# A change to a kernel

A Trainium2 kernel in raw Bass. Each change is traced through the code before it is run; then its result is given, and at the end why.

## The inputs

From the reference program:

~~~python
D_MODEL = 1024
BATCH = 1
SEQ = 256
DEPTH = 2
DEC_BATCH = 8
DEC_SEQ = 4
PAST_LEN = 2048
PAGE_SIZE = 128
MIX_WIDTH = D_MODEL
CONV_WIDTH = MIX_WIDTH // 2
CONV_K = 3
DN_HEADS = 4
DN_HEAD_DIM = (MIX_WIDTH - CONV_WIDTH) // DN_HEADS
DN_WIDTH = DN_HEADS * DN_HEAD_DIM
DN_CONV_K = 4
DN_CHUNK = 64
D_FF = 2816
N_EXPERTS = 8
TOP_K = 2
D_EXPERT = D_FF // 2
N_DENSE = (DEPTH + 1) // 2
N_MOE = DEPTH // 2
DEEPNORM_ALPHA = (2.0 * DEPTH) ** 0.25
DEEPNORM_BETA = (8.0 * DEPTH) ** -0.25
LN_EPS = 1e-5
RMS_EPS = 1e-6
OFF_CB = 0
OFF_CC = OFF_CB + CONV_WIDTH
OFF_CH = OFF_CC + CONV_WIDTH
OFF_QKV = OFF_CH + CONV_WIDTH
OFF_Z = OFF_QKV + 3 * DN_WIDTH
OFF_BETA = OFF_Z + DN_WIDTH
OFF_A = OFF_BETA + DN_HEADS
P_TOTAL = OFF_A + DN_HEADS
kernel_name = 'hymba_conv_gdn_deepnorm_adaln_step'
F32 = jnp.float32
_drawn_inputs = setup_inputs
def setup_inputs(seed: int = 0) -> dict:
    key = jax.random.key(seed)
    ks = jax.random.split(key, 32)
    nrm = jax.random.normal
    d = D_MODEL
    dt = jnp.exp(jax.random.uniform(ks[10], (DEPTH, DN_HEADS), F32, np.log(1e-3), np.log(1e-1)))
    return {
        'x_prompt': nrm(ks[0], (BATCH, SEQ, d), F32),
        'x_sample': nrm(ks[1], (DEC_BATCH, DEC_SEQ, d), F32),
        'state_conv': nrm(ks[2], (DEPTH, DEC_BATCH, CONV_K - 1, CONV_WIDTH), F32),
        'state_dn_conv': nrm(ks[3], (DEPTH, DEC_BATCH, DN_CONV_K - 1, 3 * DN_WIDTH), F32),
        'state_dn': 0.1 * nrm(ks[4], (DEPTH, DEC_BATCH, DN_HEADS, DN_HEAD_DIM, DN_HEAD_DIM), F32),
        'c_prompt': nrm(ks[5], (BATCH, d), F32),
        'c_sample': nrm(ks[6], (DEC_BATCH, d), F32),
        'w_in': nrm(ks[7], (DEPTH, d, P_TOTAL), F32) * d ** -0.5,
        'conv_w': nrm(ks[8], (DEPTH, CONV_K, CONV_WIDTH), F32) * CONV_K ** -0.5,
        'dn_conv_w': nrm(ks[9], (DEPTH, DN_CONV_K, 3 * DN_WIDTH), F32) * DN_CONV_K ** -0.5,
        'a_log': jnp.log(jax.random.uniform(ks[11], (DEPTH, DN_HEADS), F32, 1.0, 16.0)),
        'dt_bias': dt + jnp.log(-jnp.expm1(-dt)),
        'dn_norm_w': 1.0 + 0.02 * nrm(ks[12], (DEPTH, DN_HEAD_DIM), F32),
        'w_out': nrm(ks[13], (DEPTH, MIX_WIDTH, d), F32) * MIX_WIDTH ** -0.5 * DEEPNORM_BETA,
        'w_ada': nrm(ks[14], (DEPTH, d, 6 * d), F32) * d ** -0.5 * 0.2,
        'b_ada': 0.02 * nrm(ks[15], (DEPTH, 6 * d), F32),
        'ln_g': 1.0 + 0.02 * nrm(ks[16], (DEPTH, 2, d), F32),
        'ln_b': 0.02 * nrm(ks[17], (DEPTH, 2, d), F32),
        'w_ff_gate': nrm(ks[18], (N_DENSE, d, D_FF), F32) * d ** -0.5,
        'w_ff_up': nrm(ks[19], (N_DENSE, d, D_FF), F32) * d ** -0.5,
        'w_ff_down': nrm(ks[20], (N_DENSE, D_FF, d), F32) * D_FF ** -0.5 * DEEPNORM_BETA,
        'w_router': nrm(ks[21], (N_MOE, d, N_EXPERTS), F32) * d ** -0.5,
        'b_router': 0.01 * nrm(ks[22], (N_MOE, N_EXPERTS), F32),
        'w_exp_gate': nrm(ks[23], (N_MOE, N_EXPERTS, d, D_EXPERT), F32) * d ** -0.5,
        'w_exp_up': nrm(ks[24], (N_MOE, N_EXPERTS, d, D_EXPERT), F32) * d ** -0.5,
        'w_exp_down': nrm(ks[25], (N_MOE, N_EXPERTS, D_EXPERT, d), F32) * D_EXPERT ** -0.5 * DEEPNORM_BETA,
    }
def setup_inputs(seed=0):
    import zlib
    import numpy as np
    out = dict(_drawn_inputs(seed))
    spreads = {}
    factors = {'dn_norm_w': 7.359, 'b_router': 4.078}
    for name, (base, spread) in spreads.items():
        noise = np.random.default_rng([zlib.crc32(name.encode()), seed]).standard_normal(out[name].shape)
        drawn = base * np.exp(spread * noise) if base else spread * noise
        out[name] = jnp.asarray(drawn.astype(out[name].dtype))
    for name, factor in factors.items():
        out[name] = (out[name] * factor).astype(out[name].dtype)
    return out
~~~

## The kernel

This version passes the check below. Parts that the changes do not touch are left out, as marked.

~~~python
from contextlib import ExitStack
import concourse.bass as bass
from concourse import mybir
F32 = mybir.dt.float32
F32R = mybir.dt.float32r
ALU = mybir.AluOpType
ACT = mybir.ActivationFunctionType
AX_X = mybir.AxisListType.X
P = 128
D = 1024
KT = D // P
NP_ = 256
# ... lines 13 to 15 left out
N = NP_ + NS
# ... lines 17 to 29 left out
NE = 8
DX = FF // 2
XT = DX // P
# ... lines 33 to 42 left out
W_IN = [('k', 8), ('k', 9), ('q', 6), ('q', 7), ('v', 10), ('v', 11),
# ... lines 44 to 49 left out
UNIT = 32
MOVING = 2 * N // UNIT - 1
NSLOT = (NE + MOVING) * UNIT
TT = 96
NTT = N // TT
SETS = 7
PER = P // UNIT
assert NE + MOVING == PER * (SETS - 1) + 1
# ... lines 58 to 60 left out
XS += [('down', h, k) for h in range(2) for k in range(XT)]
NX = len(XS)
LASTK = {'gate': KT - 1, 'up': KT - 1, 'down': XT - 1}
DOWN0 = XS.index(('down', 0, 0))
DOWN1 = XS.index(('down', 1, 0))
# ... lines 66 to 68 left out
def width(s):
    return WIDTH[XS[s][1]] if XS[s][0] != 'down' else 512
def set_of(j):
    return NE // PER + j // PER
# ... lines 73 to 79 stand in the diff
for _x in range(6):
    AT7[DOWN0 + 3 + _x // 3, 2 * (_x % 3)] = ('rest', _x % 3, _x // 3)
for _h in range(2):
    for _x in range(2):
        AT7[(DOWN0 + 5, DOWN1 + 6)[_h], 2 * _x] = ('gate', _h, _x)
for _c in range(3):
    AT7[DOWN1 + 2 + _c, 0] = ('out', _c)
IN7 = [('iota',)] + [AT7[_at] for _at in sorted(AT7)]
UG_CUT = (0, NSLOT // 2, NSLOT)
NUG = 2 * KT
ROWS = [min(P, N - c * P) for c in range(3)]
# ... lines 91 to 337 left out
        elif s[0] in ('pt', 'wo') and s[3] == 0:
# ... lines 339 to 413 left out
def rep(ap, at, n):
    a = ap.unsqueeze(at)
    shape = list(a.shape)
    shape[at] = n
    return a.broadcast_to(shape)
def program(nc, ins, outs, steps=None):
    steps = STEPS if steps is None else steps
    with ExitStack() as ctx:
# ... lines 422 to 424 left out
        def S(name):
            if name not in sems:
                sems[name] = ctx.enter_context(nc.semaphore(name))
            return sems[name]
        bank = [ctx.enter_context(nc.psum_tensor(f"bank{i}", [P, 512], F32)) for i in range(8)]
        full = [S(f"bank_full{i}") for i in range(8)]
        read = [S(f"bank_read{i}") for i in range(8)]
# ... lines 432 to 446 left out
        ident = sb("ident", [P, P])
        ones = sb("ones", [P, P])
        tri = sb("tri", [P, P])
# ... lines 450 to 472 left out
        base = nc.sbuf_base
        base = (base + 63) // 64 * 64
# ... lines 475 to 543 left out
        X = nc.alloc_sbuf_tensor_at("X", [P, NU, P], F32, offset=hi_at)
# ... lines 545 to 574 left out
        def at_m(name, off, shape, dt=F32):
            n = 1
            for x in shape[1:]:
                n *= x
            assert mask_at + 4 * (off + n) <= limit, (name, mask_at + 4 * (off + n) - limit)
            return nc.alloc_sbuf_tensor_at(name, shape, dt, offset=mask_at + 4 * off)
# ... lines 581 to 585 left out
        assert 4 * 512 * (MOVING - 1) == 4 * BLK * 2 * SPLIT and 2 * RING == RAW
        SGX = nc.alloc_sbuf_tensor_at("SGX", [P, SETS - 1, 512], F32, offset=uh_at)
        SGU = nc.alloc_sbuf_tensor_at("SGU", [P, P], F32, offset=uh_at + 4 * (SETS - 1) * 512)
        ZO = nc.alloc_sbuf_tensor_at("ZO", [P, 3, D], F32, offset=uh_at)
# ... lines 590 to 598 stand in the diff
        YL = at_m("YL", o + SETS * 512, [P, SETS, 512], F32R); o += 2 * SETS * 512
# ... lines 600 to 606 stand in the diff
        GSL = at_m("GSL", o, [P, SETS]); o += 8
# ... lines 608 to 613 stand in the diff
        PR = at_m("PR", o, [TT, NTT, NE]); o += NTT * NE
        EQ = at_m("EQ", o, [TT, NTT, NE]); o += NTT * NE
        SELP = at_m("SELP", o, [TT, 2 * NTT + 1, NE]); o += (2 * NTT + 1) * NE
        SEL = SELP[:, NTT:2 * NTT, :]
# ... lines 618 to 622 left out
        G12 = at_m("G12", o, [TT, 2 * NTT]); o += 8
# ... lines 624 to 627 left out
        AHEAD = at_m("AHEAD", o, [TT, NE]); o += NE
        ENDS = at_m("ENDS", o, [TT, NE]); o += NE
        SHIFT = at_m("SHIFT", o, [TT, NE]); o += NE
        FIRST = at_m("FIRST", o, [TT, NE]); o += NE
# ... lines 632 to 637 stand in the diff
        def weights(s, j):
            if j < NE:
                return XW[:, s % RING, j, 0:width(s)]
            return CPU[:, 0:width(s)] if j == NE + MOVING - 1 else CP[:, j - NE, 0:width(s)]
# ... lines 642 to 656 left out
        def _(sp):
# ... lines 658 to 670 left out
            def step(s, i, base):
# ... lines 672 to 674 left out
                if k == 'start':
                    for c in range(3):
                        rows = min(P, N - c * P)
                        src = ins['x_prompt'][0, c * P:(c + 1) * P, :] if c < 2 else \
                            ins['x_sample'].rearrange("s t d -> (s t) d")
                        sp.dma_start(XIN[0:rows, c, :], src).then_inc(S("x_loaded"), 16)
# ... lines 681 to 746 left out
                elif k == 'moe':
                    w_of = {'gate': ins['w_exp_gate'], 'up': ins['w_exp_up'], 'down': ins['w_exp_down']}
                    for s_, (kind, c, k_) in enumerate(XS):
# ... lines 750 to 762 left out
                        if s_ == RING:
                            sp.dma_start(GLB[:, 0, :], ins['ln_g'][l, 1:2, :].broadcast_to([P, D])).then_inc(S("p_loaded"), 16)
                            sp.dma_start(GLB[:, 1, :], ins['ln_b'][l, 1:2, :].broadcast_to([P, D])).then_inc(S("p_loaded"), 16)
# ... lines 766 to 769 left out
            def then(ins_):
                count[0] += 1
                ins_.then_inc(S("pool_step"), 1)
                pool.wait_ge(S("pool_step"), count[0])
# ... lines 774 to 851 left out
        def _(pe):
# ... lines 853 to 912 left out
            def step(s, i, base):
# ... lines 914 to 916 left out
                if k == 'start':
                    pe.wait_ge(S("ident_made"), 1)
                    pe.wait_ge(S("x_loaded"), 48)
                    for d in range(KT):
                        for c in range(3):
                            rows = min(P, N - c * P)
# ... lines 923 to 925 left out
                elif k == 'params':
# ... lines 927 to 932 left out
                    pe.matmul(bank[1][:, 0:16], ones[0:1, :], ROW[0:1, :], start=True, stop=True).then_inc(full[1], 1)
# ... lines 934 to 1018 left out
                elif k == 'wo':
# ... lines 1020 to 1027 left out
                    elif t == 0:
                        wh = hi[half_of(x)][:, :].rearrange("p (k n) -> p k n", k=KT)
                        wl = lo[half_of(x)][:, :].rearrange("p (k n) -> p k n", k=KT)
                        for ds in [W_LOW[0:6]] + [(d,) for d in W_LOW[6:]]:
                            for y in range(2):
                                if y == 1 and ds[0] == W_LOW[0]:
                                    fill(base, 1)
                                for d in ds:
                                    if y == 0:
                                        pe.wait_ge(S("w_split"), KT * l + W_LOW.index(d) + 1)
# ... lines 1038 to 1055 left out
                elif k == 'gc':
# ... lines 1057 to 1063 left out
                    for b, u0, n_ in ((3, 0, 4), (6, 4, 4), (7, 8, 1)):
                        fill(base, b)
                        pe.matmul(bank[b][:, 0:n_ * P], ones[:, :], GU[:, u0:u0 + n_, :], start=True, stop=True).then_inc(full[b], 1)
# ... lines 1067 to 1204 left out
                elif k == 'c2':
# ... lines 1206 to 1218 left out
                    pe.matmul(bank[3][:, 0:P], WQ[:, 1, :], ident[:, :], start=False, stop=True).then_inc(full[3], 1)
# ... lines 1220 to 1310 left out
                elif k == 'moe':
                    fill(base, 7)
                    pe.matmul(bank[7][0:TT, P:2 * P], ones[:, 0:TT], tri[:, :], start=True, stop=True).then_inc(full[7], 1)
# ... lines 1314 to 1347 left out
                    pe.wait_ge(S("router_dve"), ROUTER_DVE.index("sel_made") + 1)
# ... lines 1349 to 1358 left out
                    for v in range(NUG):
                        d, c0, c1 = v % KT, UG_CUT[v // KT], UG_CUT[v // KT + 1]
                        if v == 0:
# ... lines 1362 to 1365 left out
                            pe.wait_ge(S("onehot_made"), 1)
                        elif v == KT:
                            pe.wait_ge(S("onehot_made"), 2)
# ... lines 1369 to 1401 left out
                    def unit_set(s_, t):
# ... lines 1403 to 1405 left out
                        for q in range(PER if t < SETS - 1 else width(s_) // P):
                            if t < SETS - 1:
                                u = PER * t + q
                                to, w_ = bank[t][UNIT * q:UNIT * q + UNIT, 0:width(s_)], weights(s_, u)
                            else:
                                u = PER * t
                                to, w_ = bank[t][UNIT * q:UNIT * q + UNIT, 0:P], weights(s_, u)[:, q * P:q * P + P]
# ... lines 1413 to 1436 stand in the diff
                        n_f = WIDTH[c] // P
                        if t == SETS - 1:
                            n_ = UNIT * n_f
                            return pe.transpose(bank[7][:, 0:n_], SGU[0:n_, :], ident[0:n_, 0:n_])
                        for f in range(n_f):
                            mm = pe.transpose(bank[7][:, f * P:f * P + P], SGX[:, t, f * P:f * P + P], ident[:, :])
                        return mm
                    def turn_x(c, h):
                        for j in range(4):
                            mm = pe.transpose(bank[7][0:ROWS[c], j * P:j * P + P], xT[:, 4 * h + j, c * P:c * P + ROWS[c]], ident[:, :])
                        return mm
                    def gate_rows(h, x):
                        for j in range(4):
                            g_ = mod[:, l, 5 * KT + 4 * h + j, :]
                            who = g_[:, 0:1].broadcast_to([P, P]) if x == 0 else GSEQ[:, 4 * h + j, :]
                            mm = pe.matmul(bank[7][0:(P, NS)[x], j * P:j * P + P], who, ident[:, :], start=True, stop=True)
                        return mm
                    def scatter(b, c, t):
                        v = slice(c * P, c * P + ROWS[c])
                        pe.matmul(bank[b][0:ROWS[c], :], ST[:, t, v], YH[:, t, :], start=(t == 0), stop=False)
                        return pe.matmul(bank[b][0:ROWS[c], :], ST[:, t, v], YL[:, t, :], start=False, stop=(t == SETS - 1))
# ... lines 1458 to 1462 left out
                    for s_ in range(NX):
                        for t in range(SETS):
                            unit_set(s_, t)
# ... lines 1466 to 1475 stand in the diff
                                    mm = turn_x(*of)
                                elif what == 'gate':
                                    mm = gate_rows(*of)
                                else:
                                    mm = out(*of)
                                mm.then_inc(full[7], 1)
                    pe.wait_ge(read[7], base[7] + len(IN7))
# ... lines 1483 to 1490 left out
        def _(act):
# ... lines 1492 to 1519 left out
            def step(s, i, base):
# ... lines 1521 to 1523 left out
                if k == 'start':
                    act.wait_ge(S("c_loaded"), 32)
                    act.activation(CSI[:, :], CIN[:, :], ACT.Silu).then_inc(S("c_silu"), 1)
                    for d in range(1, KT, 2):
                        got(base, d)
                        act.copy(xT[:, d, :], bank[d][:, 0:N]).then_inc(read[d], 1)
# ... lines 1530 to 1533 left out
                elif k == 'ada':
                    if ada_ends(l, s[2]):
# ... lines 1536 to 1538 left out
                        act.copy(adas[:, :], bank[4][:, :]).then_inc(read[4], 1)
                elif k == 'nu':
# ... lines 1541 to 1543 left out
                    if which == 2:
                        act.wait_ge(full[7], base[7] + 1)
                        act.copy(IOTA[:, 0:P], bank[7][0:TT, P:2 * P]).then_inc(read[7], 1)
# ... lines 1547 to 1572 left out
                elif k == 'ba':
                    got(base, 7)
                    act.copy(pb[:, 0:N - NS], bank[7][:, 0:NP_])
                    act.copy(pb[:, NP_:NP_ + P].rearrange("p (h t) -> p h t", h=H), rep(bank[7][:, NP_:N], 1, H)).then_inc(read[7], 1)
# ... lines 1577 to 1622 left out
                elif k == 'pt':
                    t = s[3]
                    b = t
                    if k == 'pt':
                        what, blk_ = W_IN[s[2]]
# ... lines 1628 to 1640 left out
                        elif what == 'c':
                            got(base, b)
                            act.wait_ge(read[t], base[t])
                            act.copy(CTM[:, t, :], bank[b][:, 0:N]).then_inc(read[b], 1)
# ... lines 1645 to 1678 left out
                elif k == 'st_out':
                    q = s[2]
                    got(base, 5)
                    act.copy(NST2[:, :] if q == 2 else NST[:, q * 512:q * 512 + 512], bank[5][0:27, :]).then_inc(read[5], 1)
# ... lines 1683 to 1700 left out
                elif k == 'mt':
                    for q, b in enumerate((2, 3, 6)):
# ... lines 1703 to 1705 left out
                        act.copy(MT[:, us, :], bank[b][:, 0:w_]).then_inc(read[b], 1)
                elif k == 'wt':
# ... lines 1708 to 1711 left out
                    act.copy(WM[:, :, :, 0:NT], bank[3][:, 0:P].rearrange("p (h q t) -> p h q t", h=H, q=NSEQ)).then_inc(read[3], 1)
                elif k == 'c0':
                    got(base, 7)
                    act.copy(OT[:, :, 0:P], bank[7][:, :].rearrange("p (h t) -> p h t", h=H)).then_inc(read[7], 1)
                elif k == 'c2':
                    got(base, 7)
                    act.copy(OT[:, :, P:NP_], bank[7][:, :].rearrange("p (h t) -> p h t", h=H)).then_inc(read[7], 1)
# ... lines 1719 to 1729 left out
                elif k == 'cs_out':
                    got(base, 6)
                    act.copy(NSC[:, :], bank[6][0:18, :]).then_inc(read[6], 1)
# ... lines 1733 to 1789 left out
                elif k == 'moe':
                    act.wait_ge(S("router_pe"), ROUTER_PE.index("logits_made") + 1)
                    act.copy(pb[:, 0:N], bank[6][:, 0:N]).then_inc(S("logits_copied"), 1)
                    def ut_hi(x):
                        act.wait_ge(S("ut_full"), x + 1)
                        v = slice(x // NTT * 512, x // NTT * 512 + 512)
                        act.copy(UTH[:, x % NTT, v], bank[x][0:TT, :]).then_inc(S("uth_made"), 1)
                    for x in range(3):
                        ut_hi(x)
                    act.wait_ge(S("router_dve"), ROUTER_DVE.index("logits_shifted") + 1)
# ... lines 1800 to 1806 left out
                    def copy(s_, j):
                        act.copy(weights(s_, NE + j).unsqueeze(1),
                                 XW[:, s_ % RING, bass.ds(unit[j], 1), 0:width(s_)]).then_inc(S("act_copied"), 1)
                    for v in range(0, NUG, 2):
                        act.wait_ge(S("ug_full"), v + 1)
                        c0, c1 = UG_CUT[v // KT], UG_CUT[v // KT + 1]
                        act.copy(UG[:, v % KT, c0:c1], bank[v % 6][:, 0:c1 - c0]).then_inc(S("ug_read_act"), 1)
# ... lines 1814 to 1819 left out
                        if v // 2 < len(ACT_COPIES):
                            copy(0, ACT_COPIES[v // 2])
                    def read7(what):
                        act.wait_ge(full[7], base[7] + IN7.index(what) + 1)
                    for s_ in range(NX):
                        kind, c, k_ = XS[s_]
                        w_ = width(s_)
                        for t in range(SETS):
                            if k_ == LASTK[kind] and kind == 'gate':
                                act.wait_ge(S("x_set"), SETS * s_ + t + 1)
                                dst, src = (SGX[:, t, 0:w_], bank[t][:, 0:w_]) if t < SETS - 1 else \
                                    (SGU[0:w_ // PER, :], bank[t][0:w_ // PER, 0:P])
                                act.activation(dst, src, ACT.Silu).then_inc(S("gate_read"), 1)
# ... lines 1833 to 1838 stand in the diff
                                    act.activation(YH[:, t, :], ZT[:, :], ACT.Copy).then_inc(S("yh_made"), 1)
                            js = [j for j in ACT_COPIES if set_of(j) == t]
                            if js and s_ + 1 < NX:
                                act.wait_ge(S("x_set"), SETS * s_ + t + 1)
                                x_loaded(act, s_ + 1, 0)
                                x_loaded(act, s_ + 1, 1)
                                for j in js:
                                    copy(s_ + 1, j)
                            if (s_, t) not in AT7:
                                continue
# ... lines 1849 to 1855 stand in the diff
                                n_f = WIDTH[x] // P
                                n_ = P if y < SETS - 1 else UNIT
                                act.copy(HX[:, 4 * x:4 * x + n_f, y * P:y * P + n_],
                                         bank[7][:, 0:n_f * n_].rearrange("p (f w) -> p f w", f=n_f)).then_inc(read[7], 1)
                                act.wait_ge(read[7], base[7] + IN7.index(AT7[s_, t]) + 1)
                                act.nop().then_inc(S("h_turned"), 1)
                            elif what == 'rest':
                                read7(AT7[s_, t])
                                x, h = of
                                act.copy(ZO[0:ROWS[x], x, 512 * h:512 * h + 512], bank[7][0:ROWS[x], :]).then_inc(read[7], 1)
                            elif what == 'gate':
                                read7(AT7[s_, t])
                                n_ = (P, NS)[of[1]]
                                act.copy(GT[0:n_, of[1], :], bank[7][0:n_, :]).then_inc(read[7], 1)
# ... lines 1870 to 1884 left out
        def _(dve):
            count = [0]
            count_u = [0]
            def then(ins_):
                count[0] += 1
                ins_.then_inc(S("dve_step"), 1)
                dve.wait_ge(S("dve_step"), count[0])
# ... lines 1892 to 1904 left out
            def centre(q):
                v = xT[:, 2 * q:2 * q + 2, :]
                dve.tensor_tensor(v, v, rep(LNM[:, :], 1, 2), ALU.subtract).then_inc(S("norm_dve"), 1)
            def make_u(U, fac, add, q, wide=True):
# ... lines 1909 to 1911 left out
                dve.tensor_tensor(v, xs, rep(fac[:, d, 1:], 3, NT), ALU.mult).then_inc(S("u_scaled"), 1)
# ... lines 1913 to 1917 left out
                dve.tensor_tensor(v, v, rep(add[:, d, 1:], 3, NT), ALU.add).then_inc(S("u_made"), 1)
# ... lines 1919 to 1929 left out
            def u_low(l, q):
                dve.wait_ge(S("uh_made"), QTR * l + q + 1)
                v = slice(2 * q, 2 * q + 2)
                dve.tensor_tensor(UL[:, v, :], U32[:, v, :], UH[:, v, :].bitcast(F32), ALU.subtract).then_inc(S("u_split"), 1)
            def w_low(l, d, x):
                dve.wait_ge(S("w_hi"), KT * l + W_HI.index(d) + 1)
                dve.tensor_tensor(WIL[:, d, :], x, WIH[:, d, :].bitcast(F32), ALU.subtract).then_inc(S("w_split"), 1)
            def low(n, m, r, b):
# ... lines 1938 to 1940 left out
                dve.tensor_tensor(lo[s_][:, 0:cols], raw[:, (n + b) % RAW, 0:cols],
                                  hi[s_][:, 0:cols].bitcast(F32), ALU.subtract).then_inc(S("lo_made"), 1)
# ... lines 1943 to 1947 left out
            def step(s, i, base):
# ... lines 1949 to 2022 left out
                elif k in ('pt', 'wo'):
# ... lines 2024 to 2041 left out
                    else:
                        what, blk_ = W_IN[s[2]]
# ... lines 2044 to 2147 left out
                elif k == 'ul':
                    dve.wait_ge(S("u_hi_made"), 2 * l + 2)
                    dve.wait_ge(full[1], TILE_FULL[l, 6, 1])
                    for h in range(2):
                        dve.tensor_tensor(UL[:, 4 * h:4 * h + 4, :], UM[:, 4 * h:4 * h + 4, :], UH2[h][:, :, :].bitcast(F32),
                                          ALU.subtract).then_inc(S("u_low_made"), 1)
                elif k == 'ts':
# ... lines 2155 to 2158 left out
                    dve.tensor_tensor(part(lo_x[slot][:, :]), part(raw[:, slot, :]), home[HOMES[j]][:, :, :].bitcast(F32),
                                      ALU.subtract).then_inc(S("tile_split"), 1)
# ... lines 2161 to 2190 left out
                elif k == 'tm':
# ... lines 2192 to 2195 left out
                    dve.tensor_tensor(TTm[:, :, :], rep(ident[:, :], 1, NU), TTm[:, :, :], ALU.subtract).then_inc(S("t_made"), 1)
# ... lines 2197 to 2200 left out
                elif k == 'Y' and s[3] == 'C':
                    got(base, 5)
                    dve.tensor_tensor(TTm[:, DEC, :], TTm[:, DEC, :], bank[5][:, 0:P], ALU.subtract).then_inc(read[5], 1)
                    dve.wait_ge(read[5], base[5] + 1)
                elif k == 'X' and s[2] < 32:
                    for b, v in diagonal(s[3]):
                        got(base, b)
                        dve.tensor_tensor(X[v, 0:DEC, v], bank[b][v, 0:32 * DEC].rearrange("p (u t) -> p u t", u=DEC),
                                          rep(lev[s[2]][v, v], 1, DEC), ALU.mult).then_inc(read[b], 1)
                    for b, _ in diagonal(s[3]):
                        dve.wait_ge(read[b], base[b] + 1)
                elif k == 'Y' and s[2] < 32:
                    for b, v in diagonal(s[3]):
                        got(base, b)
                        both = Tboth[v, :, 0:DEC, v]
                        dve.tensor_tensor(both, both, bank[b][v, :].rearrange("p (x u t) -> p x u t", x=2, u=DEC),
                                          ALU.subtract).then_inc(read[b], 1)
# ... lines 2218 to 2231 left out
                elif k == 'Y':
                    b, bt, us = GRP[s[3]]
                    n_ = len(us)
                    if s[2] >= 32:
                        for to, up, down in corners(s[2]):
# ... lines 2237 to 2243 left out
                            dve.tensor_tensor(v, v, src(up), ALU.subtract).then_inc(read[b], 1)
# ... lines 2245 to 2257 left out
                elif k == 'c1':
# ... lines 2259 to 2262 left out
                    dve.tensor_tensor(V[:, DEC, :], bank[3][:, 0:P], WQ[:, 0, :], ALU.subtract).then_inc(read[3], 1)
# ... lines 2264 to 2303 left out
                elif k == 'lnm':
                    which = 2 * l + s[2]
                    o_ = which * KT
                    g_, b_ = pT[:, 1, o_:o_ + KT], pT[:, 1, 32 + o_:32 + o_ + KT]
# ... lines 2308 to 2318 left out
                    dve.tensor_scalar(LNM[:, :], bank[6][:, 0:N], 1.0 / D, None, ALU.mult).then_inc(S("norm_dve"), 1)
# ... lines 2320 to 2325 left out
                    dve.scalar_tensor_tensor(LNR[:, :], bank[7][:, 0:N], 1.0 / D, MSQ[:, :], ALU.mult,
                                             ALU.subtract).then_inc(S("norm_dve"), 1)
# ... lines 2328 to 2330 left out
                elif k == 'nu':
# ... lines 2332 to 2340 left out
                    def scale(q):
                        v = xT[:, 2 * q:2 * q + 2, :]
                        dve.tensor_tensor(v, v, rep(LNR[:, :], 1, 2), ALU.mult).then_inc(S("norm_dve"), 1)
# ... lines 2344 to 2366 left out
                elif k == 'ffn':
                    dve.wait_ge(S("sd_stored"), 16)
                    dve.wait_ge(S("sp_stored"), 16)
                    def finish(r, c):
# ... lines 2371 to 2383 left out
                        dve.tensor_tensor(HL[:, bass.ds(j * 2, 2), :], HF[:, :, :], HH[:, bass.ds(j * 2, 2), :].bitcast(F32),
                                          ALU.subtract).then_inc(S("h_split"), 1)
# ... lines 2386 to 2415 left out
                elif k == 'moe':
# ... lines 2417 to 2426 left out
                    dve.wait_ge(S("router_pe"), ROUTER_PE.index("logits_turned") + 1)
# ... lines 2428 to 2436 left out
                    dve.tensor_tensor(PR[:, :, :], lg, rep(top, 2, NE), ALU.subtract).then_inc(S("router_dve"), 1)
# ... lines 2438 to 2442 left out
                    def ut_lo(x):
                        dve.wait_ge(S("uth_made"), x + 1)
                        v = slice(x // NTT * 512, x // NTT * 512 + 512)
                        dve.tensor_tensor(UTL[:, x % NTT, v], bank[x][0:TT, :], UTH[:, x % NTT, v].bitcast(F32),
                                          ALU.subtract).then_inc(S("utl_made"), 1)
                    ut_lo(0)
                    then(dve.tensor_scalar(IOTA[:, 2 * P:4 * P], IOTA[:, 0:2 * P], float(2 * P), None, ALU.add))
                    dve.wait_ge(S("router_pe"), ROUTER_PE.index("placed") + 1)
                    place = bank[6][0:TT, 4 * NE:7 * NE].rearrange("p (c j) -> p c j", c=NTT)
                    then(dve.tensor_tensor(TMP8[:, :, :], rep(bank[6][0:TT, 7 * NE:8 * NE], 2, NE),
                                           rep(IOTA[:, UNIT - 1:NE * UNIT:UNIT], 1, NE), ALU.is_gt))
                    then(dve.tensor_reduce(UNITS[:, :], TMP8[:, :, :], AX_X, ALU.add))
                    then(dve.tensor_tensor(TMP8[:, :, :], rep(UNITS[:, :], 1, NE), BEFORE[:, :, :], ALU.mult))
                    dve.tensor_tensor(SLOT[:, :, :], place, rep(FIRST[:, :], 1, NTT), ALU.add)
                    then(dve.tensor_reduce(AHEAD[:, :], TMP8[:, :, :], AX_X, ALU.add))
                    then(dve.tensor_tensor(SHIFT[:, :], AHEAD[:, :], BEYOND[:, :], ALU.add))
                    then(dve.scalar_tensor_tensor(OVER[:, :, :], place, UNIT + 0.5, rep(SHIFT[:, :], 1, NTT), ALU.is_gt, ALU.mult))
                    then(dve.tensor_tensor(SLOT[:, :, :], SLOT[:, :, :], OVER[:, :, :], ALU.add))
                    def picked(to, src):
                        then(dve.tensor_tensor(PICK[:, :, :, :], rep(src, 1, 2), SE[:, :, :, :], ALU.mult))
                        then(dve.tensor_reduce(to.rearrange("p (x c) -> p x c", x=2), PICK[:, :, :, :], AX_X, ALU.add))
                    picked(S12[:, :], SLOT[:, :, :])
                    def onehot(v):
                        for c in range(NTT):
                            op = dve.tensor_scalar(OH[:, c, v], IOTA[:, v], S12[:, c:c + 1], None, ALU.is_equal)
                        then(op)
                        for c in range(NTT):
                            op = dve.scalar_tensor_tensor(OH[:, c, v], IOTA[:, v], S12[:, NTT + c:NTT + c + 1],
                                                          OH[:, c, v].bitcast(F32), ALU.is_equal, ALU.add)
                        op.then_inc(S("onehot_made"), 1)
                    onehot(slice(UG_CUT[0], UG_CUT[1]))
                    ut_lo(1)
                    ut_lo(2)
                    ut_lo(3)
                    ut_lo(4)
# ... lines 2478 to 2483 stand in the diff
                    then(dve.tensor_reduce(XIDF[:, :], TMPX[:, :, :], AX_X, ALU.add))
                    dve.tensor_scalar(XID[:, :], XIDF[:, :], NE - 1.0, None, ALU.min).then_inc(S("units_known"), 1)
                    def gates():
                        dve.wait_ge(S("router_exp"), 1)
                        then(dve.tensor_tensor(PR[:, :, :], PR[:, :, :], SEL[:, :, :], ALU.mult))
                        then(dve.tensor_reduce(top, PR[:, :, :], AX_X, ALU.add))
                        then(dve.reciprocal(top, top))
                        then(dve.tensor_tensor(PR[:, :, :], PR[:, :, :], rep(top, 2, NE), ALU.mult))
# ... lines 2492 to 2500 stand in the diff
                    def copy(s_, j):
                        dve.tensor_copy(weights(s_, NE + j).unsqueeze(1),
                                        XW[:, s_ % RING, bass.ds(unit[j], 1), 0:width(s_)]).then_inc(S("dve_copied"), 1)
# ... lines 2504 to 2506 left out
                    for v in range(1, NUG, 2):
# ... lines 2508 to 2510 left out
                        copy(0, DVE_COPIES[v // 2])
                        if v == 3:
                            gates()
                    for j in DVE_COPIES[NUG // 2:]:
                        copy(0, j)
                    def mixed(b, c, h, signal, n_):
                        v = slice(512 * h, 512 * h + 512)
                        r_ = ROWS[c]
                        dve.tensor_tensor(ZT[0:r_, :], bank[b][0:r_, :], GT[0:r_, c // 2, :], ALU.mult).then_inc(signal, 1)
                        dve.wait_ge(signal, n_)
                        then(dve.tensor_tensor(ZO[0:r_, c, v], ZT[0:r_, :], ZO[0:r_, c, v], ALU.add))
                        return dve.bn_stats(BS[0:r_, c, h, :], ZO[0:r_, c, v])
                    for s_ in range(NX):
                        kind, c, k_ = XS[s_]
                        w_ = width(s_)
                        for t in range(SETS):
                            if k_ == LASTK[kind] and kind == 'up':
                                dve.wait_ge(S("x_set"), SETS * s_ + t + 1)
                                dve.wait_ge(S("gate_read"), SETS * c + t + 1)
                                v, src = (SGX[:, t, 0:w_], bank[t][:, 0:w_]) if t < SETS - 1 else \
                                    (SGU[0:w_ // PER, :], bank[t][0:w_ // PER, 0:P])
                                dve.tensor_tensor(v, v, src, ALU.mult).then_inc(S("up_read"), 1)
                            elif k_ == LASTK[kind] and kind == 'down':
                                if t < SETS - 1:
                                    dve.wait_ge(S("yh_made"), SETS * c + t + 1)
                                    dve.scalar_tensor_tensor(YL[:, t, :], bank[t][:, :], GSL[:, t:t + 1], YH[:, t, :].bitcast(F32),
                                                             ALU.mult, ALU.subtract).then_inc(S("yl_made"), 1)
                                else:
                                    dve.wait_ge(S("x_set"), SETS * s_ + t + 1)
                                    dve.scalar_tensor_tensor(ZT[:, :].rearrange("p (q j) -> p q j", q=PER), rep(bank[t][:, 0:P], 1, PER),
                                                             GSL[:, t:t + 1], rep(MASK4[:, :], 2, P),
                                                             ALU.mult, ALU.mult).then_inc(S("spread"), 1)
                                    dve.wait_ge(S("yh_made"), SETS * c + t + 1)
                                    dve.tensor_tensor(YL[:, t, :], ZT[:, :], YH[:, t, :].bitcast(F32),
                                                      ALU.subtract).then_inc(S("yl_made"), 1)
                            js = [j for j in DVE_COPIES if set_of(j) == t]
                            if js and s_ + 1 < NX:
                                dve.wait_ge(S("x_set"), SETS * s_ + t + 1)
                                x_loaded(dve, s_ + 1, 0)
                                x_loaded(dve, s_ + 1, 1)
                                for j in js:
                                    copy(s_ + 1, j)
# ... lines 2553 to 2566 stand in the diff
                    for c in range(3):
                        dve.wait_ge(S("y_full"), c + 1)
                        then(mixed((7, 0, 1)[c], c, 1, S("y_read"), c + 1))
                        dve.bn_aggr(MV[0:ROWS[c], c, :], BS[0:ROWS[c], c, :, :]).then_inc(S("y_made"), 1)
                    dve.wait_ge(S("p_loaded"), 160 + 32)
                    for c in range(3):
                        rows = ROWS[c]
                        dve.wait_ge(S("y_made"), c + 1)
                        then(dve.scalar_tensor_tensor(ZO[0:rows, c, :], ZO[0:rows, c, :], MV[0:rows, c, 0:1],
                                                      GLB[0:rows, 0, :], ALU.subtract, ALU.mult))
                        dve.wait_ge(S("ln_rstd"), 2 * DEPTH - 1 + 2 * c + 2)
                        dve.scalar_tensor_tensor(ZO[0:rows, c, :], ZO[0:rows, c, :], RS[0:rows, c:c + 1], GLB[0:rows, 1, :],
# ... lines 2579 to 2583 left out
_OUTS = [(1, NP_, D), (NSEQ, NT, D), (DEPTH, 1, CK - 1, CW), (DEPTH, 1, DK - 1, QT * P), (DEPTH, 1, H, P, P),
# ... lines 2585 to 2601 left out
~~~

## The check

Each version is built for the chip and then run in the instruction-level simulator with its race detector on. The run must end, and the outputs must be finite and agree with the reference within bounds. A version can fail by a data race, a semaphore race, a deadlock, NaN or inf, wrong values, a read of memory that it has not written, or a refusal by the build. The simulator fills memory that was never written with NaN and refuses most reads of bytes that still belong to an earlier tile.

## Change 1, to the kernel above

~~~diff
--- before.py
+++ after.py
@@ -73,7 +73,6 @@
 def copied(js, s, t):
     return len(js) * s + sum(set_of(j) <= t for j in js)
 AT7 = {(2, t): ('mask', t) for t in range(SETS)}
-AT7[3, 0] = ('share',)
 for _c in range(len(WIDTH)):
     for _t, _at in enumerate(((1, 0), (1, 2), (1, 4), (1, 6), (2, 1), (2, 3), (2, 5))):
         AT7[2 * KT * (_c + 1) + _at[0], _at[1]] = ('turn', _c, _t)
@@ -590,9 +589,9 @@
         GT = nc.alloc_sbuf_tensor_at("GT", [P, 2, 512], F32, offset=uh_at + 4 * 3 * D)
         UTH = at_m("UTH", 0, [TT, NTT, D], F32R)
         UTL = at_m("UTL", NTT * D, [TT, NTT, D], F32R)
-        OH = at_m("OH", 2 * NTT * D, [TT, NTT, NSLOT], F32R)
+        OH = at_m("OH", 2 * NTT * D, [TT, NTT, NSLOT + P - UNIT], F32R)
         HX = at_m("HX", 0, [P, XT, NSLOT])
-        o = XT * NSLOT
+        o = max(XT * NSLOT, 2 * NTT * D + NTT * (NSLOT + P - UNIT))
         CPU = at_m("CPU", o, [P, 512]); o += 512
         UG = at_m("UG", o, [P, KT, NSLOT])
         YH = at_m("YH", o, [P, SETS, 512], F32R)
@@ -600,7 +599,7 @@
         assert KT * NSLOT <= 2 * SETS * 512
         ST = at_m("ST", o, [P, SETS, N], F32R); o += SETS * N
         GLB = at_m("GLB", o, [P, 2, D]); o += 2 * D
-        ZT = at_m("ZT", o, [P, 512]); o += 512 + 256
+        ZT = at_m("ZT", o, [P, 512]); o += 512 + 224
         BS = at_m("BS", o, [P, 3, 2, 6]); o += 40
         MV = at_m("MV", o, [P, 3, 2]); o += 8
         RS = at_m("RS", o, [P, 3]); o += 8
@@ -608,6 +607,8 @@
         OWN = at_m("OWN", o, [P, SETS]); o += 8
         MASK4 = at_m("MASK4", o, [P, PER]); o += 8
         M2 = at_m("M2", o, [TT, NTT, 3]); o += 16
+        G3 = at_m("G3", o, [P, SETS, 3]); o += 24
+        GQ = at_m("GQ", o, [P, SETS, 6 * NTT]); o += 6 * NTT * SETS + 2
         o = max(o, (221280 - mask_at) // 4)
         IOTA = at_m("IOTA", o, [TT, NSLOT]); o += NSLOT
         IDX = at_m("IDX", o, [P, NE]); o += NE
@@ -632,6 +633,7 @@
         BEYOND = at_m("BEYOND", o, [TT, NE]); o += NE
         TMPX = at_m("TMPX", o, [TT, MOVING, NE]); o += MOVING * NE
         XIDF = at_m("XIDF", o, [TT, MOVING]); o += MOVING + 7
+        IDM = at_m("IDM", o, [TT, NTT, TT + 6], F32R); o += NTT * (TT + 6) + 6
         GSEQ = at_m("GSEQ", o, [P, KT, NS]); o += KT * NS
         XID = at_m("XID", o, [TT, MOVING], mybir.dt.int32); o += MOVING + 7
         block = ctx.enter_context(nc.Block())
@@ -1413,24 +1415,13 @@
                             mm = pe.matmul(to, x_[:, k_, UNIT * u:UNIT * u + UNIT], w_, start=(k_ == 0), stop=(k_ == LASTK[kind]))
                         mm.then_inc(S("x_set"), 1)
                     def mask(t):
+                        if t == 0:
+                            pe.wait_ge(S("share_made"), 1)
+                        else:
+                            pe.wait_ge(S("share_read"), t)
                         for c in range(NTT):
-                            if t < SETS - 1:
-                                mm = pe.transpose(bank[7][:, c * TT:c * TT + TT], OH[:, c, t * P:t * P + P].bitcast(F32), ident[0:TT, 0:TT])
-                                continue
-                            for q in range(PER):
-                                mm = pe.matmul(bank[7][UNIT * q:UNIT * q + UNIT, c * TT:c * TT + TT],
-                                               OH[:, c, t * P:t * P + UNIT].bitcast(F32), ident[0:TT, 0:TT], start=True, stop=True)
-                        return mm
-                    def share():
-                        pe.wait_ge(S("share_made"), 1)
-                        for t in range(SETS):
-                            for q in range(1 if t < SETS - 1 else PER):
-                                rows, at_ = (slice(0, P), slice(t * P, t * P + P)) if t < SETS - 1 else \
-                                    (slice(UNIT * q, UNIT * q + UNIT), slice(t * P, t * P + UNIT))
-                                for c in range(NTT):
-                                    pe.matmul(bank[7][rows, 4 * t:4 * t + 3], OH[:, c, at_].bitcast(F32), M2[:, c, :],
-                                              start=(c == 0), stop=(c == NTT - 1))
-                                mm = pe.matmul(bank[7][rows, 4 * t + 3:4 * t + 4], IOTA[0:1, at_], ones[0:1, 0:1], start=True, stop=True)
+                            mm = pe.matmul(bank[7][:, c * (TT + 6):c * (TT + 6) + TT + 6], OH[:, c, t * P:t * P + P], IDM[:, c, :],
+                                           start=True, stop=True)
                         return mm
                     def turn_h(c, t):
                         pe.wait_ge(S("up_read"), SETS * c + t + 1)
@@ -1466,10 +1457,10 @@
                             if (s_, t) in AT7:
                                 what, *of = AT7[s_, t]
                                 pe.wait_ge(read[7], base[7] + IN7.index(AT7[s_, t]))
+                                if AT7[s_, t] == ('turn', 0, 0):
+                                    pe.wait_ge(S("share_read"), SETS)
                                 if what == 'mask':
                                     mm = mask(*of)
-                                elif what == 'share':
-                                    mm = share()
                                 elif what == 'turn':
                                     mm = turn_h(*of)
                                 elif what == 'rest':
@@ -1833,6 +1824,7 @@
                             elif k_ == LASTK[kind] and kind == 'down':
                                 if t < SETS - 1:
                                     act.wait_ge(S("x_set"), SETS * s_ + t + 1)
+                                    act.wait_ge(S("gsl_made"), 1)
                                     act.activation(YH[:, t, :], bank[t][:, :], ACT.Copy, scale=GSL[:, t:t + 1]).then_inc(S("yh_made"), 1)
                                 else:
                                     act.wait_ge(S("spread"), c + 1)
@@ -1849,7 +1841,8 @@
                             what, *of = AT7[s_, t]
                             if what == 'mask':
                                 read7(AT7[s_, t])
-                                act.copy(ST[:, of[0], :], bank[7][:, 0:N]).then_inc(read[7], 1)
+                                act.copy(ST[:, of[0], :].rearrange("p (c w) -> p c w", c=NTT),
+                                         bank[7][:, 0:NTT * (TT + 6)].rearrange("p (c w) -> p c w", c=NTT)[:, :, 0:TT]).then_inc(read[7], 1)
                             elif what == 'turn':
                                 read7(AT7[s_, t])
                                 x, y = of
@@ -2478,6 +2471,9 @@
                     ut_lo(5)
                     then(dve.tensor_scalar(IOTA[:, 4 * P:NSLOT], IOTA[:, 0:NSLOT - 4 * P], float(4 * P), None, ALU.add))
                     onehot(slice(UG_CUT[1], UG_CUT[2]))
+                    dve.wait_ge(S("onehot_made"), 2)
+                    dve.tensor_copy(OH[:, :, NSLOT:].rearrange("p c (q w) -> p c q w", w=UNIT),
+                                    rep(OH[:, :, NSLOT - UNIT:NSLOT].bitcast(F32), 2, PER - 1))
                     then(dve.scalar_tensor_tensor(ENDS[:, :], UNITS[:, :], float(UNIT), AHEAD[:, :], ALU.mult, ALU.add))
                     then(dve.tensor_tensor(TMPX[:, :, :], rep(ENDS[:, :], 1, MOVING),
                                            rep(IOTA[:, UNIT - 1:MOVING * UNIT:UNIT], 2, NE), ALU.is_lt))
@@ -2492,9 +2488,21 @@
                         picked(G12[:, :], PR[:, :, :])
                         dve.tensor_copy(M2[:, :, 0], S12[:, 0:NTT])
                         dve.tensor_tensor(M2[:, :, 1], G12[:, 0:NTT], G12[:, NTT:2 * NTT], ALU.subtract)
-                        dve.tensor_copy(M2[:, :, 2], G12[:, NTT:2 * NTT]).then_inc(S("share_made"), 1)
+                        then(dve.tensor_copy(M2[:, :, 2], G12[:, NTT:2 * NTT]))
+                        dve.tensor_copy(IDM[:, :, 0:TT], rep(ident[0:TT, 0:TT], 1, NTT))
+                        then(dve.tensor_copy(IDM[:, :, TT:TT + 3], M2[:, :, :]))
+                        dve.tensor_tensor(IDM[:, :, TT + 3:TT + 6], M2[:, :, :], IDM[:, :, TT:TT + 3].bitcast(F32),
+                                          ALU.subtract).then_inc(S("share_made"), 1)
                         dve.tensor_copy(GSEQ[:, :, :].rearrange("p k (s t) -> p k s t", t=NT),
                                         rep(mod[:, l, 5 * KT:6 * KT, 1:], 3, NT))
+                        then(dve.tensor_reduce(OWN[:, 0:1], tri[:, :], AX_X, ALU.add))
+                        for t in range(1, SETS - 1):
+                            dve.tensor_scalar(OWN[:, t:t + 1], OWN[:, 0:1], -1.0, t * P + P + 1.0, ALU.mult, ALU.add)
+                        for q in range(PER):
+                            op = dve.tensor_scalar(OWN[UNIT * q:UNIT * q + UNIT, SETS - 1:SETS], OWN[UNIT * q:UNIT * q + UNIT, 0:1],
+                                                   -1.0, NSLOT - UNIT + P - UNIT * q + 1.0, ALU.mult, ALU.add)
+                        then(op)
+                        dve.tensor_scalar(OWN[:, 0:1], OWN[:, 0:1], -1.0, P + 1.0, ALU.mult, ALU.add)
                         then(dve.tensor_reduce(MASK4[:, :], ident[:, :].rearrange("p (q j) -> p q j", q=PER), AX_X, ALU.add))
                     dve.wait_ge(S("units_known"), 1)
                     unit = {j: dve.value_load(XID[0:1, j:j + 1], min_val=0, max_val=NE - 1) for j in DVE_COPIES}
@@ -2553,14 +2561,17 @@
                             if (s_, t) not in AT7:
                                 continue
                             what, *of = AT7[s_, t]
-                            if what == 'share':
+                            if what == 'mask':
                                 dve.wait_ge(full[7], base[7] + IN7.index(AT7[s_, t]) + 1)
-                                g_ = bank[7][:, 0:4 * SETS].rearrange("p (t x) -> p t x", x=4)
-                                dve.tensor_copy(OWN[:, :], g_[:, :, 3])
-                                then(dve.tensor_copy(GSL[:, :], g_[:, :, 2]))
-                                then(dve.tensor_tensor(OWN[:, :], OWN[:, :], g_[:, :, 0], ALU.is_equal))
-                                then(dve.tensor_tensor(OWN[:, :], OWN[:, :], g_[:, :, 1], ALU.mult))
-                                dve.tensor_tensor(GSL[:, :], GSL[:, :], OWN[:, :], ALU.add).then_inc(read[7], 1)
+                                dve.tensor_copy(GQ[:, t, :].rearrange("p (c x) -> p c x", c=NTT),
+                                                bank[7][:, 0:NTT * (TT + 6)].rearrange("p (c w) -> p c w", c=NTT)[:, :, TT:]).then_inc(
+                                                    S("share_read"), 1)
+                                if t == SETS - 1:
+                                    dve.wait_ge(S("share_read"), SETS)
+                                    then(dve.tensor_reduce(G3[:, :, :], GQ[:, :, :].rearrange("p t (c x) -> p t x c", x=3), AX_X, ALU.add))
+                                    then(dve.tensor_tensor(OWN[:, :], OWN[:, :], G3[:, :, 0], ALU.is_equal))
+                                    then(dve.tensor_tensor(OWN[:, :], OWN[:, :], G3[:, :, 1], ALU.mult))
+                                    dve.tensor_tensor(GSL[:, :], G3[:, :, 2], OWN[:, :], ALU.add).then_inc(S("gsl_made"), 1)
                             elif what == 'out':
                                 dve.wait_ge(full[7], base[7] + IN7.index(AT7[s_, t]) + 1)
                                 then(mixed(7, of[0], 0, read[7], base[7] + IN7.index(AT7[s_, t]) + 1))
~~~

### Trace

1. Hunks in order.
- AT7 loses ('share',) at (3,0).
- OH grows to [96,3,896], and o becomes max(XT*NSLOT, OH end). CPU, UG, YH, YL, ST, GLB and ZT shift.
- ZT's pad drops from 256 to 224. G3 and GQ are new, and IDM [96,3,102] F32R is new.
- PE mask becomes three F32R matmuls into bank 7. share() goes. ('turn',0,0) also waits share_read.
- ACT waits gsl_made before YH. Its ST copy takes 96 of each 102 columns.
- DVE replicates OH's tail, builds IDM and OWN, then at masks reads bank 7 into GQ and makes GSL.

2. Constants: N=288, NTT=3, MOVING=17, NSLOT=800, SETS=7, XT=11. HX ends at 8800 floats. OH ends at 6144+3*896=8832, so o=8832 and CPU begins exactly where OH ends. The shift is 32, and the ZT pad returns 32, so BS and everything through M2 keep their addresses. UG takes 6400 of the 7168 floats of YH+YL.

3. Space. M2 ends at 21408, G3 at 21432 (21 used) and GQ at 21560 (126 used). mask_at is left out, so whether max() absorbs this is open. Above byte 221280 the printed allocations are IOTA 800, IDX 8, PR 24, EQ 24, SELP 56, G12 8, four of NE 32, BEYOND 8, TMPX 136, XIDF 24, IDM 312, GSEQ 256 and XID 24, together 1712 floats or 6848 bytes. The names used but not printed (SLOT, OVER, S12, PICK, SE, TMP8, BEFORE, UNITS) suggest about 288 floats, another 1152 bytes. That gives 229280 against the physical 229376. `limit` is left out, so the fit is tight but no printed line breaks it.

4. OH tail: does the copy hold the right columns? Source OH[:,:,768:800] is [96,3,32], and rep gives [96,3,3,32]. The destination 800:896 splits into 3 by 32. The shapes match. It waits onehot_made 2, the last writer's increment. For t=6, OH[:,c,768:896] is four copies of the last unit, so partition 32q+r is slot 768+r, as the removed quadrant loop gave.

5. Does PE read the tail after it is written? PE's first mask waits share_made, incremented on a DVE instruction much later in the same queue. The Trainium skill ("PSUM — Partial Sum Buffer") calls the VectorE queue strict FIFO, and several `then` waits lie between the tail copy and that increment. The UG readers use only columns below 800.

6. Matmul legality. The stationary operand is [96,128], the moving one [96,102], and the output is 128 partitions by 102 fp32 columns. Outputs lie at 0, 102 and 204, ending at 306, inside one bank. Each has start=True and none accumulates later, so clearing bits costs nothing. Both operands are F32R tiles written through F32R outputs. Every IDM column 0..101 is written: 0:96 by ident, 96:99 by M2, 99:102 by the residual.

7. Precision. OH and ident are 0 or 1. Slot numbers are integers up to 800. Gates are held as rounded high plus residual. The residual reads IDM after a `then`, so it sees the landed high part. M2's last column now has a `then` before IDM reads it; the two earlier writes precede it in the FIFO.

8. GQ layout. Per tile c there are six values, hi 0..2 then lo 0..2. `(c x)` with x=3 regroups 18 as six groups of three, and reduction over the six adds hi and lo of all tiles. G3 columns 0,1,2 are slot, difference and second gate, the old meaning.

9. OWN numbering: does it equal the old IOTA row? IOTA[0:128] is the column sum of tri. Place comparisons (`UNIT + 0.5`, `IOTA[:, UNIT-1::UNIT]` against counts) make it one-based, so tri[p,j]=1 for p<=j. The row sum is 128-p.
- t=1: -(128-p)+257 = 129+p, slot 128+p one-based.
- t=5: 641+p, correct.
- t=6, q=3: -(128-p)+800-32+128-96+1 = 673+p; at p=96 it is 769, correct.
- t=0 is done last, in place: p+1.
Readers of OWN[:,0:1] come before that overwrite, behind `then(op)`. Partition starts 0/32/64/96 are aligned.

10. Indices. IN7 is iota followed by mask 0..6 at 1..7, then the turns. PE, ACT and DVE all use IN7.index, so removing share shifts all three alike. ACT alone increments read[7] for masks.

11. Handshake. Mask 0 waits share_made. Mask 1 waits share_read 1 and read[7] base+2. Mask 6 waits share_read 6 and base+7. Turn (0,0) waits share_read 7. PE therefore never overwrites bank 7 or signals again before both readers finish, and HX cannot replace OH early, since mask 6's matmuls were read.

12. Deadlock? DVE at (2,t) for t >= 2 first needs x_set of (2,t), which PE raised before mask t. gates() runs at v==3, before the s_ loop, so share_made precedes mask 0. gsl_made is raised at (2,6), long before any down step. ACT reaches its own read with no direct wait on DVE there. No cycle appears.

13. GSL. The old path ordered GSL by read[7]; that wait is gone with share(). ACT now waits gsl_made 1. DVE's YL waits yh_made, which follows it. The seven GQ writes are closed by `wait_ge(share_read, SETS)` before the reduce.

14. Bank 7 readers: are ACT's ST copy and DVE's GQ copy ordered? Both wait only on full[7]>=base+t+2, so they may run together on one bank and the same quadrants. The skill's PSUM page says two engines on one bank and quadrant collide, reads against reads included, with wrong data on silicon. Their columns are disjoint and neither writes PSUM. A detector of conflicting accesses needs a write; one modelling bank collisions would object. No printed line orders the pair, so this suspicion stays open.

15. Weighing. Values, layout, numbering, aliasing and semaphores all close. What stays open is the read/read overlap of step 14, a real hazard on the chip that the simulator may not count, and the tight unseen limit. The riskiest new access is DVE's bank 7 read: against PE it is closed by `pe.wait_ge(S("share_read"), t)`, against ACT by nothing. The forecast is a pass, with a bank conflict as the chief alternative.

Verdict before the run: it passes the check (chance of passing: 66 in 100).

### Result

The version failed with a data race.

~~~text
PsumBankConflict: PSUM bank conflict (core 0): Activation READ(bank7) and the earlier DVE READ(bank7) both use PSUM bank 7, partitions 0-31, and nothing orders them: the earlier instruction is DVE instruction #929 and engine Activation is only synchronized with DVE instructions through #920.
Prior Instruction I-15598 : DVE TensorCopy wait:S[bank_full7]>=54 out=[dt.float32@GQ_154_set:[[126, 128], [1, 18]]] in=[dt.float32@bank7_set+96:[[512, 128], [102, 3], [1, 6]]]  update:S[share_read]++1
Current Instruction I-11966 : ACT TensorCopy wait:S[bank_full7]>=54 out=[dt.float32r@ST_143_set:[[2016, 128], [1, 288]]] in=[dt.float32@bank7_set:[[512, 128], [102, 3], [1, 96]]]  update:S[bank_read7]++1
~~~

## Trying a fix

Step 14 found this fault: the ACT ST copy and DVE instruction #929, the GQ copy, both pass `bank_full7` >= 54 and read bank 7 unordered; ACT knows DVE only through #920. ACT must wait for that mask's `share_read`; PE already waits for both readers before refilling.

~~~diff
--- before.py
+++ after.py
@@ -1842,4 +1842,5 @@
                             if what == 'mask':
                                 read7(AT7[s_, t])
+                                act.wait_ge(S("share_read"), of[0] + 1)
                                 act.copy(ST[:, of[0], :].rearrange("p (c w) -> p c w", c=NTT),
                                          bank[7][:, 0:NTT * (TT + 6)].rearrange("p (c w) -> p c w", c=NTT)[:, :, 0:TT]).then_inc(read[7], 1)
~~~

For mask t, ACT now reads after DVE's increment number t + 1. The next DVE read follows PE's wait on `read[7]`, so the reverse pair is ordered too. DVE reaches its mask copy at (2, t) without a printed wait on ACT's copy of that mask, so no cycle appears. The main remaining risks are a hidden second race over GQ, G3 or IDM space and the left-out waits. Chance of passing: 86 in 100.

The patched version passed the check.

The run confirms that ordering ACT's `ST` copy after DVE's `GQ` copy removes the bank conflict and that no further fault was hidden, on the simulator alone, since the patched version was not run on a chip. The patch cures the fault. It gives up the overlap of the two reads. Making DVE wait for ACT's increment of `read[7]` would be another place to mend.

## Why change 1 failed

The deciding rule is on the Trainium skill's PSUM page: two engines on one bank and quadrant need an order, reads against reads included, disjoint columns or not. `share_read` and `read[7]` held back PE, not the other reader. In the kernel before the change each of the two had one reader: the mask had ACT, the share had DVE. A chip would be harmed too where the reads overlap. This kernel on a chip: not run.

The trace in hindsight. Step 14 had the pair, the shared wait and the page's rule, and wrote "No printed line orders the pair". Step 15 then discounted it as an overlap "the simulator may not count" and forecast a pass. It leaned, without support, on the detector needing a write, although step 14 also allowed that one modelling bank collisions would object. Its "semaphores all close" is false too: no semaphore orders this pair.

Step 14's phrase "A detector of conflicting accesses needs a write" is false for PSUM banks. Step 11's handshake is right for PE against each reader but says nothing of reader against reader.

Step 2's 32 floats hold: 8832 - 8800 = 32 and 256 - 224 = 32. So do these counts: 306 columns in the bank, 673+p at q=3, 1712 floats for the listed buffers. Step 3's 288 floats for unprinted buffers is a guess, not a count.

To carry over. When a change gives a PSUM bank a second reader on another engine, look for an order between the two reads, such as a wait by one reader, direct or through another engine, on the other's completion; a shared wait on the producer alone leaves two reads of one bank and quadrant unordered, a conflict even at disjoint columns.
